# A change to a kernel

A Trainium2 kernel in raw Bass. Each change is traced through the code before it is run; then its result is given, and at the end why.

## The inputs

From the reference program:

~~~python
D_MODEL = 1024
BATCH = 1
SEQ = 256
DEPTH = 2
CHUNK = 64
Q_BLOCK = 128
EPS = 1e-6
ML_HEADS = 4
ML_HD = 256
ML_W = ML_HEADS * ML_HD
ML_CONV = 4
GLA_HEADS = 4
GLA_DK = 64
GLA_DV = 128
GLA_WK = GLA_HEADS * GLA_DK
GLA_W = GLA_HEADS * GLA_DV
GLA_RANK = 16
GLA_TAU = 16.0
DSA_HEADS = 4
DSA_HD = 128
DSA_W = DSA_HEADS * DSA_HD
IDX_HEADS = 8
IDX_DIM = 64
TOPK_MAX = 256
REL_BUCKETS = 32
REL_MAX_DIST = 128
D_MIX = ML_W + GLA_W + DSA_W
COLUMN_LAYOUT = (
    ('ml_q', ML_W), ('ml_k', ML_W), ('ml_v', ML_W), ('ml_o', ML_W), ('ml_z', ML_W),
    ('ml_i', ML_HEADS), ('ml_f', ML_HEADS),
    ('gla_q', GLA_WK), ('gla_k', GLA_WK), ('gla_v', GLA_W), ('gla_a', GLA_RANK), ('gla_r', GLA_W),
    ('dsa_q', DSA_W), ('dsa_k', DSA_W), ('dsa_v', DSA_W), ('dsa_z', DSA_W),
    ('idx_q', IDX_HEADS * IDX_DIM), ('idx_k', IDX_DIM), ('idx_w', IDX_HEADS),
)
N_IN = sum(width for _, width in COLUMN_LAYOUT)
DEPTH_2 = 1
D_FF = 2816
A_HEADS = 8
A_HEAD_DIM = 64
def setup_inputs(seed=0):
    out = dict(first_inputs(seed))
    for name, value in second_inputs(seed + 1).items():
        if name != "x":
            out[name + "_2"] = value
    return out
def setup_inputs(seed=0):
    import zlib
    import numpy as np
    out = dict(_drawn_inputs(seed))
    spreads = {}
    factors = {'ml_conv_b': 6.504,
     'ml_b_i': 64.0,
     'ml_norm_g': 4.247,
     'gla_b_a': 8.0,
     'gla_norm_g': 6.184,
     'dsa_q_g': 8.0,
     'dsa_k_g': 8.0,
     'rel_bias': 3.843,
     'ffn1_norm_2': 3.202,
     'mix_norm_2': 3.166,
     'gmlp_ln_g_2': 8.0,
     'gmlp_ln_b_2': 51.002,
     'gmlp_b_s_2': 4.285,
     'b_gate_2': 8.0,
     'ffn2_norm_2': 3.488}
    for name, (base, spread) in spreads.items():
        noise = np.random.default_rng([zlib.crc32(name.encode()), seed]).standard_normal(out[name].shape)
        drawn = base * np.exp(spread * noise) if base else spread * noise
        out[name] = jnp.asarray(drawn.astype(out[name].dtype))
    for name, factor in factors.items():
        out[name] = (out[name] * factor).astype(out[name].dtype)
    return out
~~~

## The kernel

This version passes the check below. Parts that the changes do not touch are left out, as marked.

~~~python
from contextlib import ExitStack
import numpy as np
import concourse.bass as bass
from concourse import mybir
F32 = mybir.dt.float32
F32R = mybir.dt.float32r
I32 = mybir.dt.int32
ALU = mybir.AluOpType
ACT = mybir.ActivationFunctionType
AX_X = mybir.AxisListType.X
P = 128
D = 1024
T = 256
# ... lines 14 to 16 left out
RAW = 5
RING = 5
SLOT = 1024
R_IK, R_IQ, R_DQ, R_DK, R_GQ, R_GK, R_GV, R_DV = 1, 2, 6, 8, 10, 12, 14, 16
R_MQ, R_MV, R_DZ, R_GR, R_MO, R_MZ, R_END = 18, 34, 38, 42, 46, 54, 62
DQ_SLOT = 6
MQ_SLOT = 26
GATED = R_END - R_DZ
# ... lines 25 to 30 left out
FFN_SLOTS = 3 * FFN_TILES
MIX_IN_SLOTS, GATE_SLOTS, BRANCH_SLOTS, MIX_OUT_SLOTS = 20, 16, 8, 8
FFN1_AT = LAYERS * LAYER_SLOTS
MIX_AT = FFN1_AT + FFN_SLOTS
BRANCH_AT = MIX_AT + MIX_IN_SLOTS + GATE_SLOTS
# ... lines 36 to 58 left out
def on_vector(p):
    if p < 0:
        return p in (-RING, -RING + 1)
    if p < LAYER_SLOTS:
        if p == 8:
# ... lines 64 to 74 stand in the diff
C_SEL = C_LEV + (LEVELS - 1) * P
C_CAUS = C_SEL + 4 * P
C_END = C_CAUS + 3 * P
HOT = 384
YS = 4
V_G, V_MG, V_GG, V_DQ, V_DK, V_GAINS = 0, 8, 16, 20, 21, 22
V_CW, V_CB, V_GB, V_BI, V_BF, V_WA = 22, 86, 102, 104, 105, 106
# ... lines 82 to 84 left out
NEG = -1e30
BARRED, TAKEN = -1e38, -3e38
# ... lines 87 to 98 left out
def build(nc, d, out):
    ctx = ExitStack()
    with ctx:
        def sb(name, shape, dt=F32):
            return ctx.enter_context(nc.sbuf_tensor(name, shape, dt))
        def sem(name):
            return ctx.enter_context(nc.semaphore(name))
        raw = sb("raw", [P, RAW, SLOT])
        ring = sb("ring", [P, RING, 2, SLOT], F32R)
        const = sb("const", [P, C_END])
# ... lines 109 to 118 left out
        rms = sb("rms", [P, 1024])
# ... lines 120 to 122 left out
        score = sb("score", [P, 384])
        top8 = sb("top8", [P, 16])
        kf = sb("kf", [P, 16])
        qf = sb("qf", [P, 16])
# ... lines 127 to 133 stand in the diff
        gb = sb("gb", [P, 2, T])
        gs = sb("gs", [P, 3, 512])
        qke = sb("qke", [P, 2, 2, 2, T])
        gat = sb("gat", [P, 1536])
        gv = sb("gv", [P, 2, 512])
        ca = sb("ca", [P, 2, T])
        ex = sb("ex", [P, 4, T])
        mq = sb("mq", [P, 8, T])
# ... lines 142 to 144 left out
        rden = sb("rden", [P, T])
# ... lines 146 to 160 left out
        relu4 = lg[:, :, :].rearrange("p a t -> p (a t)").rearrange("p (h n) -> p h n", h=4)
# ... lines 162 to 166 left out
        hot = emr[0:64, :, :].rearrange("p a t -> p (a t)")[:, 0:HOT]
        hot_r = ys[0:64, 2, :, :].rearrange("p a t -> p (a t)")[:, 0:HOT]
        rb_r, rb_hi = ys[0:64, 3, 0, 0:4], ys[0:64, 3, 0, 8:12]
        rows_r = ys[0:64, 0, :, :].rearrange("p a t -> p (a t)")
        dtok = y[:, 0:8, :].rearrange("p a t -> p (a t)").rearrange("p (r n) -> p r n", r=4)
# ... lines 172 to 177 stand in the diff
        ident = const[:, C_ID:C_ID + P]
        ones = const[:, C_ONE:C_ONE + P]
        tri = const[:, C_TRI:C_TRI + P]
        names = """g_in const_in par_in par2_in rb_in bias_ps bias_sb bias_out bias_in pads hi y_hi y_lo x_f x_hi b_hi b_lo rest_in tap
        dve_steps act_steps pool_steps slots_used evac gated
        sq ssq var0 rms0 u_hi u_lo early xs_free sq_sum rms_last last_f x_g ffn_t ffn_u x_lo gatef gateln arow gateT gateT_ev iwT iwT_ev rows dec_d dec_e dec_m emr_in
        gl_ps gl_x gl_abs gl_ln gl_cum lev_d lev_e lev_q lev_k lev_ps lev_ev levx_ev
        gout gout_ev gsq gssq gvar grms idx_ps idx_relu idx_used pen
        dsq dvar drms k_scaled tokT dqk_in rows_hi rows_lo bias_r pick_in dl_ps dl dl_max dl_e dl_p dT dT_ev dpv dpv_ev
        conv_out conv_e mqk_in ms mp mnum hj hsq hssq hvar hrms
        sum_out x_new ffn_e ffn_h a_ps a_max a_e a_p a_T a_T_ev a_pv a_pv_ev
        at_done wT_in wT_cut ln_in ge_t ge_e ge_done ln_v ln_r vln sg sg_done mo_e merged stored""".split()
        S = {n: sem(n) for n in names}
        slot_in = [sem(f"slot_in{s}") for s in range(RAW)]
        lo = [sem(f"lo{s}") for s in range(RAW)]
# ... lines 193 to 197 left out
        def _(sp):
            def fetch(g, slot):
                p = g % LAYER_SLOTS
                if g < FFN1_AT and DQ_SLOT <= p < DQ_SLOT + 8:
                    first, q = slot - (p - DQ_SLOT) % 4, (p - DQ_SLOT) % 4
                    src = d["w"][first:first + 4, :, 2 * P * q:2 * P * (q + 1)].rearrange("j p n -> p j n")
                    sp.dma_start(raw[:, g % RAW, :].rearrange("p (j n) -> p j n", j=4), src)\
                        .then_inc(slot_in[g % RAW], 16)
                else:
                    sp.dma_start(raw[:, g % RAW, :], d["w"][slot]).then_inc(slot_in[g % RAW], 16)
# ... lines 208 to 216 left out
            sp.dma_start(const[:, C_LEV:], d["const"][:, C_LEV:]).then_inc(S["rest_in"], 16)
# ... lines 218 to 226 left out
            for g in range(RAW, TOTAL_SLOTS):
                sp.wait_ge(lo[g % RAW], g // RAW)
# ... lines 229 to 239 left out
        def _(pool):
            def split(p, reg=0, per=0):
# ... lines 242 to 251 stand in the diff
            pool.wait_ge(S["rb_in"], 64)
            pool.tensor_copy(hot_r, hot)
            pool.tensor_copy(rb_hi, rb[:])
            pool.tensor_copy(rb_r[0:32, :], rb[0:32, :]).then_inc(S["bias_r"], 1)
            pool.wait_ge(S["bias_r"], 1)
            pool.tensor_tensor(rb_r[32:64, :], rb[32:64, :], rb_hi[32:64, :].bitcast(F32), ALU.subtract)\
                .then_inc(S["bias_r"], 1)
            pool.wait_ge(S["bias_r"], 2)
# ... lines 260 to 262 left out
            for it in range(LAYERS):
# ... lines 264 to 282 left out
                def clear_rows():
                    pool.wait_ge(S["slots_used"], it * LAYER_SLOTS + 1)
                    pool.memset(rows_r.bitcast(F32), 0.0).then_inc(S["rows_hi"], 1)
# ... lines 286 to 314 left out
        def _(act):
# ... lines 316 to 321 left out
            def inverse_root(n, v, r, ready, count, done):
                act.wait_ge(ready, count)
                step(act.activation(r, v, ACT.Ln))
                act.activation(r, r, ACT.Exp, scale=-0.5).then_inc(done, 1)
# ... lines 326 to 328 left out
            def split(p, reg=0, per=0):
# ... lines 330 to 332 left out
                act.wait_ge(slot_in[g % RAW], reg * (16 * per // RAW) + 16 * (g // RAW + 1))
                act.activation(ring[:, g % RING, 0, :], raw[:, g % RAW, :], ACT.Copy).then_inc(S["hi"], 1)
# ... lines 335 to 364 left out
            act.dma_start(const[:, 0:C_LEV], d["const"][:, 0:C_LEV]).then_inc(S["const_in"], 16)
            early(None, par, V_G, range(4, KT))
            act.dma_start(par[:, V_MG:], d["par"][0][:, V_MG:]).then_inc(S["par_in"], 16)
            split(-RING + 2)
            squares(0)
# ... lines 370 to 376 stand in the diff
                split(p)
            for it in range(LAYERS):
                act.wait_ge(S["par_in"], it * 16 + 16)
                def row_results():
# ... lines 381 to 384 left out
                    act.activation(iwr[0:8, :], rows[96:104, :], ACT.Copy).then_inc(S["evac"], 1)
                def early_result(r):
                    act.wait_ge(S["early"], it * EARLY + r + 1)
                    act.sem_inc(S["evac"], 1)
                def evacuate(r):
                    act.wait_ge(S["slots_used"], it * LAYER_SLOTS + slots_until(r))
                    src = ps[r % 4]
# ... lines 392 to 401 left out
                    elif r < R_MV:
                        m = r - R_MQ
                        if m >= 2:
                            act.wait_ge(S["mqk_in"], it * 16 + (m - 1))
                        ins = act.activation(ca[:, m % 2, :], src[:, 0:T], ACT.Identity,
                                             scale=par[:, V_CW + 4 * m + 3:V_CW + 4 * m + 4],
                                             bias=par[:, V_CB + m:V_CB + m + 1])
                    elif r < R_DZ:
                        m = r - R_MV
                        if m == 0:
                            act.wait_ge(S["lev_ps"], it * (LEVELS + 1) + LEVELS + 1)
# ... lines 413 to 423 stand in the diff
                    step(act.activation(gate[0:4, G_E, :], gate[0:4, G_E, :], ACT.Exp, scale=-1.0))
                    act.activation(gate[0:4, G_E, :], gate[0:4, G_E, :], ACT.Ln, bias=1.0).then_inc(S["gateln"], 1)
# ... lines 426 to 435 left out
                def forget_softplus():
                    act.wait_ge(S["gl_abs"], it + 1)
                    step(act.activation(gs[:, 1, :], gs[:, 1, :], ACT.Exp, scale=-1.0))
                    act.activation(gs[:, 1, :], gs[:, 1, :], ACT.Ln, bias=1.0).then_inc(S["gl_ln"], 1)
                def decay_top(h):
                    act.wait_ge(S["rows"], it * 4 + h + 1)
                    act.activation(emr[:, h, :], ps[6 + h % 2][:, T:2 * T], ACT.Exp, scale=-1.0).then_inc(S["emr_in"], 1)
                def decay(h):
                    act.wait_ge(S["dec_d"], it * 4 + h + 1)
                    act.activation(dec[:, h, :], dec[:, h, :], ACT.Exp, scale=-1.0).then_inc(S["dec_e"], 1)
                def level_exp(lv):
# ... lines 447 to 449 left out
                    n, half = 1 << lv, 1 << (lv - 1)
                    dst = gs[:, 2, :].rearrange("p (m n) -> p m n", n=n)
                    src = gs[:, 1, :].rearrange("p (m n) -> p m n", n=n)
# ... lines 453 to 455 left out
                def across():
                    act.wait_ge(S["lev_ps"], it * (LEVELS + 1) + LEVELS + 1)
                    for e in range(2):
                        act.activation(gax[:, e, :, :].rearrange("p a t -> p (a t)"), ps[6 + e][:, 0:T],
                                       ACT.Copy).then_inc(S["levx_ev"], 1)
                def dsa_square(w, tt):
                    if w:
                        act.wait_ge(S["evac"], it * R_END + R_DK + tt + 1)
                    else:
                        act.wait_ge(S["tokT"], it * 4 + 2)
                    for h in range(4):
                        c = 8 * w + 4 * tt + h
                        out = sqs[:, c * P:(c + 1) * P] if w else dtok[:, tt, h * P:(h + 1) * P]
                        ins = act.activation(out, dtok[:, 2 * w + tt, h * P:(h + 1) * P], ACT.Square,
                                             accum_out=kf[:, c:c + 1])
                    ins.then_inc(S["dsq"], 1)
                def dsa_across(w, c):
                    act.wait_ge(S["tokT"], it * 4 + 2 * w + c + 1)
                    dst = dqk[:, 4 * w + 2 * c:4 * w + 2 * c + 2, :].rearrange("p a t -> p (a t)")
# ... lines 475 to 478 left out
                    ins.then_inc(S["dqk_in"], 1)
                def rows_hi():
                    act.wait_ge(S["arow"], it * 3 + 3)
                    act.wait_ge(S["rows_hi"], it * 2 + 1)
                    act.activation(rows_r[0:4, :], gate[0:4, G_M:G_FM + 1, :].rearrange("p r t -> p (r t)"), ACT.Copy)\
                        .then_inc(S["rows_hi"], 1)
                def gla_square():
                    act.wait_ge(S["dl"], it * 3 + 3)
# ... lines 487 to 489 left out
                def ml_square(g):
                    act.wait_ge(S["gated"], it * GATED + (R_MO - R_DZ + 4 * g + 4))
                    act.activation(mq[:, 4 * g:4 * g + 4, :].rearrange("p a t -> p (a t)"),
# ... lines 493 to 499 stand in the diff
                    act.dma_start(par[:], d["par"][it + 1]).then_inc(S["par_in"], 16)
                def load_bias():
                    act.wait_ge(S["bias_out"], 16)
                    for u, (h0, nh, n, first) in enumerate(((0, 4, P, T - 1), (0, 2, T, P - 1), (2, 2, T, P - 1))):
                        src = bass.AP(bias_rows, h0 * P * HOT + first, [[HOT - 1, P], [P * HOT, nh], [1, n]])
                        act.dma_start(biasm[:, u, :].rearrange("p (h n) -> p h n", h=nh), src)\
                            .then_inc(S["bias_in"], 16)
                def dsa_exp(u):
                    act.wait_ge(S["dl_max"], it * 3 + u + 1)
# ... lines 509 to 516 stand in the diff
                    act.activation(pT[:, u, :], ps[4 + u % 2][:, :], ACT.Copy).then_inc(S["dT_ev"], 1)
                def dsa_out(g):
                    act.wait_ge(S["dpv"], it * 2 + g + 1)
                    act.activation(y[:, 4 + 2 * g:6 + 2 * g, :].rearrange("p a t -> p (a t)"), ps[4 + g][:, :],
                                   ACT.Copy, scale=0.5).then_inc(S["dpv_ev"], 1)
                def gla_outs():
                    act.wait_ge(S["gout"], it + 1)
                    for c in range(2):
                        act.activation(y[:, 2 * c:2 * c + 2, :].rearrange("p a t -> p (a t)"), ps[6 + c][:, :],
                                       ACT.Copy).then_inc(S["gout_ev"], 1)
                def gla_root():
                    log_and_exp()
# ... lines 529 to 535 stand in the diff
                        act.wait_ge(S["slots_used"], it * LAYER_SLOTS + (IN_SLOTS + i - YS + 1))
                    act.activation(ys[:, i % YS, 0, :], y[:, i, :], ACT.Copy).then_inc(S["y_hi"], 1)
                def ml_root(g):
                    log_and_exp()
                    inverse_root(it, var[:, 0:512], rms[:, 0:512], S["hvar"], it * 2 + g + 1, S["hrms"])
# ... lines 541 to 634 left out
            def m_evacuate(r):
                done = MIX_AT + (r + 1 if r < 8 else 12 if r < 10 else 16 if r < 12 else r + 5)
                act.wait_ge(S["slots_used"], done)
                src = ps[r % 4]
# ... lines 639 to 644 left out
                else:
                    c, dst = r - 16, mq if r < 24 else dqk
                    ins = act.activation(dst[:, c % 8, :], src[:, 0:T], ACT.Tanh, scale=0.5,
                                         bias=gains2[:, U_B + c:U_B + c + 1])
                ins.then_inc(S["evac"], 1)
# ... lines 650 to 657 stand in the diff
                if h >= 2:
                    act.wait_ge(S["a_pv"], h - 1)
                act.activation(pml[:, h % 2, :], ps[7][:, 0:384], ACT.Copy).then_inc(S["a_T_ev"], 1)
# ... lines 661 to 664 left out
            def gelu_tanh(c):
                act.wait_ge(S["ge_t"], c + 1)
                act.activation(gs[:, c % 2, :], gs[:, c % 2, :], ACT.Tanh, scale=GELU_B).then_inc(S["ge_e"], 1)
            def branch_hi(k):
# ... lines 669 to 673 left out
                act.activation(branch(k, 0), branch_in(k), ACT.Copy).then_inc(S["b_hi"], 1)
# ... lines 675 to 704 left out
            def merged(n):
# ... lines 706 to 730 left out
        def _(dve):
            step = Steps(dve, S["dve_steps"])
            tt, ts, stt = dve.tensor_tensor, dve.tensor_scalar, dve.scalar_tensor_tensor
            def flat(ap):
                return ap.rearrange("p a t -> p (a t)")
            def refine(v, r):
                step(tt(v, v, r, ALU.mult))
                step(tt(v, v, r, ALU.mult))
                step(stt(r, v, -3.0, r, ALU.add, ALU.mult))
            def mean_square(dst, src, n, done):
                ts(dst, src, 1.0 / n, EPS, ALU.mult, ALU.add).then_inc(done, 1)
# ... lines 742 to 794 left out
            def update_x(n, slots, by):
                for b in range(4):
# ... lines 797 to 800 left out
                    dst = flat(x[:, 2 * b:2 * b + 2, :])
# ... lines 802 to 820 left out
            for it in range(LAYERS):
                def rows_lo():
# ... lines 823 to 830 left out
                def evacuated(r):
                    dve.wait_ge(S["evac"], it * R_END + r + 1)
# ... lines 833 to 856 left out
                def index_sum(p):
                    for e in range(2):
                        h = 2 * p + e
                        dve.wait_ge(S["idx_relu"], it * 8 + h + 1)
                        for k, (a, b) in enumerate(((0, P), (P, 3 * P))):
                            src, w = ps[4 + e][:, a:b], iw[:, k, h:h + 1]
# ... lines 863 to 871 left out
                def forget_abs():
                    dve.wait_ge(S["gl_x"], it + 1)
                    stt(gs[:, 1, :], gs[:, 0, :], -1.0, gs[:, 0, :], ALU.mult, ALU.max).then_inc(S["gl_abs"], 1)
# ... lines 875 to 885 left out
                def top(rounds):
                    for _ in range(rounds):
                        dve.max(top8[:, 0:8], score[:, 0:P])
                        step(dve.max(top8[:, 8:16], score[:, P:3 * P]))
# ... lines 890 to 896 stand in the diff
                    ts(dec[:, h, T:3 * P], ps[6 + h % 2][:, P:T], aT[:, 1, h:h + 1], 0.0, ALU.subtract, ALU.max)\
# ... lines 898 to 915 stand in the diff
                    ref = b[:, :, :, half - 1:half].broadcast_to((P, 2, T // n, n))
                    if lv >= 3:
# ... lines 918 to 930 left out
                def level_take(lv):
                    if lv == 0:
                        dve.wait_ge(S["lev_ps"], it * (LEVELS + 1) + 1)
                    n, half = (1 << lv, (1 << lv) // 2) if lv else (P, 0)
# ... lines 935 to 937 left out
                    for e in range(2):
                        src = ps[6 + e][:, :].rearrange("p (a m n) -> p a m n", a=4, n=n)[:, :, :, half:]
                        dst = gat4[:, e, :, :].rearrange("p a (m n) -> p a m n", n=n)[:, :, :, half:]
# ... lines 941 to 950 left out
                def dsa_logit(u):
                    dve.wait_ge(S["bias_in"], it * 48 + 48)
                    dve.wait_ge(S["dl_ps"], it * 3 + u + 1)
                    nh, n = (4, P) if u == 0 else (2, T)
                    pen = score[:, 0:P] if u == 0 else score[:, P:3 * P]
                    for q in range(nh):
                        at = slice(q * n, (q + 1) * n)
                        f = q if u == 0 else 4 + 2 * (u - 1) + q
                        ins = stt(lg[:, u, at], ps[4 + u % 2][:, at], qf[:, f:f + 1], biasm[:, u, at],
                                  ALU.mult, ALU.add)
                    ins.then_inc(S["dl"], 1)
                    dve.wait_ge(S["dl"], it * 3 + u + 1)
# ... lines 963 to 970 stand in the diff
                    c = 0 if u == 0 else 2 + 2 * u
                    step(dve.reciprocal(lsum[:, c:c + nh], lsum[:, c:c + nh]))
                    L = lg[:, u, :].rearrange("p (h n) -> p h n", h=nh)
                    r = lsum[:, c:c + nh].rearrange("p (h o) -> p h o", o=1).broadcast_to((P, nh, n))
                    tt(L, L, r, ALU.mult).then_inc(S["dl_p"], 1)
# ... lines 976 to 986 left out
                def convolve(m):
                    evacuated(R_MQ + m)
                    w = par[:, V_CW + 4 * m:V_CW + 4 * m + 4]
                    dst = ca[:, m % 2, :]
# ... lines 991 to 1001 left out
                            step(ins)
                    ins.then_inc(S["conv_out"], 1)
# ... lines 1004 to 1010 stand in the diff
                    stt(pml[:, h % 2, :], ps[6][:, 0:384], 1.0 / 64, dec[:, h, :], ALU.mult, ALU.mult)\
                        .then_inc(S["mp"], 1)
# ... lines 1013 to 1023 left out
                def ml_norm(g):
                    dve.wait_ge(S["hrms"], it * 2 + g + 1)
                    refine(var[:, 0:512], rms[:, 0:512])
                    for i in range(4):
                        k = 4 * g + i
                        ins = stt(y[:, 8 + k, :], y[:, 8 + k, :], gains[:, V_MG + k:V_MG + k + 1],
                                  rms[:, i // 2 * T:(i // 2 + 1) * T], ALU.mult, ALU.mult)
                    step(ins)
                def output_gate(r):
# ... lines 1033 to 1046 stand in the diff
                jobs = {8: [(index_columns,), (index_sum, 0)], 9: [(index_sum, 1)],
                        10: [(forget_abs,), (rows_lo,), (index_sum, 2)],
                        11: [(gate_columns,), (index_sum, 3), (bar,)], 12: [(forget_scan,), (layer_gains,)],
                        13: [(decay, 0), (top, 1)], 14: [(decay, 1), (top, 1)],
                        15: [(decay, 2), (top, 1)], 16: [(decay, 3), (level_distance, 1), (top, 1), (dsa_mean, 1)],
                        17: [(top, 1)], 18: [(dsa_factors, 1), (top, 1)], 19: [(top, 1)],
                        20: [(top, 1)], 22: [(dsa_mean, 0), (penalty,)], 23: [(dsa_factors, 0)],
                        24: [(dsa_logit, 0)], 25: [(dsa_logit, 1)], 26: [(dsa_scale, 0)],
                        27: [(dsa_scale, 1), (dsa_logit, 2)], 29: [(dsa_scale, 2)],
                        30: [(gla_mean,)],
                        44: [(ml_weight, 0)], 45: [(ml_weight, 1)], 46: [(ml_divide, 0)],
                        47: [(ml_weight, 2)], 48: [(ml_divide, 1), (gla_norm, 0)], 49: [(ml_weight, 3)],
# ... lines 1059 to 1064 left out
                def early_result(r):
                    dve.wait_ge(S["slots_used"], it * LAYER_SLOTS + (r + 1))
                    if r == 0:
                        times_factor(rows[0:104, :], 0, 1.0)
                    elif r < R_IQ:
                        times_factor(ik[:], r, 1.0)
                    else:
                        times_factor(iq[:, r - R_IQ, :], r % 4, 0.125)
                if it == 0:
                    dve.wait_ge(S["bias_sb"], 4)
# ... lines 1075 to 1110 left out
            def ffn(at, n, h_done, y_done, last):
# ... lines 1112 to 1115 left out
                def up(f, slot):
# ... lines 1117 to 1161 left out
                        split(p)
            ffn(FFN1_AT, 2, 0, LAYERS * OUT_SLOTS, False)
# ... lines 1164 to 1174 stand in the diff
                step(dve.reciprocal(lsum[:, c:c + 2], lsum[:, c:c + 2]))
                ts(lg[:, h % 2, 0:P], lg[:, h % 2, 0:P], lsum[:, c:c + 1], None, ALU.mult)
                ts(lg[:, h % 2, P:384], lg[:, h % 2, P:384], lsum[:, c + 1:c + 2], None, ALU.mult)\
                    .then_inc(S["a_p"], 1)
            def gelu_in(c):
                dve.wait_ge(S["evac"], LAYERS * R_END + (12 if c < 2 else 16))
                src = gv[:, c, :] if c < 2 else flat(y[:, 2 * c - 4:2 * c - 2, :])
# ... lines 1182 to 1184 left out
                tt(t, t, src, ALU.mult).then_inc(S["ge_t"], 1)
            def gelu_out(c):
                dve.wait_ge(S["ge_e"], c + 1)
                src = gv[:, c, :] if c < 2 else flat(y[:, 2 * c - 4:2 * c - 2, :])
                t = gs[:, c % 2, :]
                step(stt(src, t, 1.0, src, ALU.add, ALU.mult))
            def layer_stats():
# ... lines 1192 to 1194 left out
                for c in range(2):
                    ins = dve.bn_aggr(rden[:, 16 + 2 * c:18 + 2 * c], rden[:, 8 * c:8 * c + 6])
                step(ins)
# ... lines 1198 to 1215 stand in the diff
                b = gat4[:, 0, pr, :].rearrange("p (o i) -> p o i", o=1).broadcast_to((P, 2, P))
                dst = ps[4 + pr][:, T:2 * T]
                step(tt(dst.rearrange("p (c i) -> p c i", c=2), src, b, ALU.add))
                stt(dst, y[:, pr, :], 0.5, dst, ALU.mult, ALU.mult).then_inc(S["sg_done"], 1)
            def branch_lo(k):
                dve.wait_ge(S["b_hi"], k + 1)
                tt(branch(k, 1), branch_in(k), branch(k, 0).bitcast(F32), ALU.subtract)\
                    .then_inc(S["b_lo"], 1)
            jobs2 = {8: [(softmax, 0), (softmax, 1)], 11: [(softmax_scale, 0), (softmax_scale, 1)],
                     12: [(softmax, 2)], 14: [(softmax_scale, 2), (softmax, 3)],
# ... lines 1226 to 1234 stand in the diff
            def early_result(r):
                dve.wait_ge(S["slots_used"], MIX_AT + r + 1)
                times_factor(dqk[:, r, :], r % 4, 0.125 if r < 4 else 1.0)
# ... lines 1238 to 1242 left out
            for p in range(MIX_AT, MIX_AT + 5):
                split(p)
# ... lines 1245 to 1253 stand in the diff
                split(MIX_AT + p)
            dve.wait_ge(S["evac"], LAYERS * R_END + 32)
# ... lines 1256 to 1264 stand in the diff
                        split_y(mq[:, i, :], i % YS, y_done + i + 1)
                split(BRANCH_AT + n)
# ... lines 1267 to 1284 left out
        def _(pe):
# ... lines 1286 to 1308 left out
                tile_product(bank, 0, slot, xs_part, range(KT // 2, KT), first=False).then_inc(S["slots_used"], 1)
            def first_two(a, b, rhs, ready, b_hi, b_lo, late=False):
                def part(bank, slot, k, wp, xp, start=False, stop=False):
# ... lines 1312 to 1371 left out
            def bias_product():
                pe.wait_ge(S["bias_r"], 2)
# ... lines 1374 to 1382 left out
            for it in range(LAYERS):
                def arrived(j):
                    pe.wait_ge(lo[j % RAW], it * (LAYER_SLOTS // RAW) + (j // RAW + 1))
                def evacuated(r):
                    pe.wait_ge(S["evac"], it * R_END + r + 1)
                def bank_free(r):
# ... lines 1389 to 1395 stand in the diff
                        pe.wait_ge(S["early"], it * EARLY + r - 4 + 1)
                def index_columns():
                    evacuated(0)
# ... lines 1399 to 1410 left out
                def spread_rows(h):
                    if h == 0:
                        pe.wait_ge(S["gateT_ev"], it + 1)
                        pe.wait_ge(S["pick_in"], 1)
                        pe.wait_ge(S["rows_lo"], it + 1)
# ... lines 1416 to 1578 left out
                for p in range(IN_SLOTS):
# ... lines 1580 to 1590 left out
                    else:
                        r = done[0]
                        if r == 2:
                            arrived(p)
                            if it == 0:
                                pe.wait_ge(S["bias_sb"], 1)
                                pe.wait_ge(S["const_in"], 16)
                            around_squares(2, p, it)
                        elif r > 1:
                            bank_free(r)
                            arrived(p)
                            tile_product(r % 4, 0, p, xs_part, freed=(r == EARLY - 1)).then_inc(S["slots_used"], 1)
                        if r == 1:
                            arrived(0)
                            first_two((0, 0), (1, 1), xs_part, early_ready(it),
                                      lambda: pe.wait_ge(S["hi"], it * LAYER_SLOTS + 2), lambda: arrived(1), it == 0)
# ... lines 1607 to 1615 left out
            def here(n):
                pe.wait_ge(lo[n % RAW], n // RAW + 1)
# ... lines 1618 to 1623 left out
                tile_product(3, 0, at + 3, xs_part).then_inc(S["slots_used"], 1)
# ... lines 1625 to 1633 left out
                    tile_product(2 * (f % 2), 0, slot, xs_part).then_inc(S["slots_used"], 1)
# ... lines 1635 to 1637 left out
                    tile_product(2 * (f % 2) + 1, 0, slot + 1, xs_part).then_inc(S["slots_used"], 1)
# ... lines 1639 to 1759 left out
    half, exact = 16, 8
# ... lines 1761 to 1820 left out
    both = in_tiles(np.concatenate([a["w_branch_attn_2"][0], a["w_branch_gmlp_2"][0]], 0))
# ... lines 1822 to 1841 left out
    ln = np.concatenate([a["gmlp_ln_g_2"][0], a["gmlp_ln_b_2"][0]])
# ... lines 1843 to 1856 left out
~~~

## The check

Each version is built for the chip and then run in the instruction-level simulator with its race detector on. The run must end, and the outputs must be finite and agree with the reference within bounds. A version can fail by a data race, a semaphore race, a deadlock, NaN or inf, wrong values, a read of memory that it has not written, or a refusal by the build. The simulator fills memory that was never written with NaN and refuses most reads of bytes that still belong to an earlier tile.

## Change 1, to the kernel above

~~~diff
--- before.py
+++ after.py
@@ -64,11 +64,11 @@
             return True
         if p < EARLY + 2:
             return p == 3
-        return p >= 44 and p % 3 == 0
+        return p >= 54 and p % 3 == 0
     if FFN1_AT <= p < MIX_AT or p >= FFN2_AT:
         f = p - FFN1_AT if p < MIX_AT else p - FFN2_AT
         return f % 2 == 1 and f < FFN_SLOTS - 4
-    return p % 3 == 0 and p not in range(MIX_AT, MIX_AT + 5)
+    return p % 3 == 0 and p >= MIX_AT + 9 and p != BRANCH_AT + 6
 LEVELS = 8
 C_ID, C_ONE, C_TRI = 0, P, 2 * P
 C_LEV = 3 * P
@@ -127,7 +127,7 @@
         dqk = sb("dqk", [P, 8, T])
         dv = sb("dv", [P, 2, 512])
         lg = sb("lg", [P, 3, 512])
-        lmax = sb("lmax", [P, 16])
+        lmin = sb("lmin", [P, 16])
         lsum = sb("lsum", [P, 16])
         gq = sb("gq", [P, 2, T])
         gk = sb("gk", [P, 2, T])
@@ -172,6 +172,10 @@
         ps = [ctx.enter_context(nc.psum_tensor(f"ps{b}", [P, 512], F32)) for b in range(8)]
         var_ps, rms_ps = ps[7][:, 0:T], ps[7][:, T:2 * T]
         cum_ps = ps[5][:, :].rearrange("p (c t) -> p c t", c=2)
+        def dvar_ps(w):
+            return ps[R_DK % 4 if w else R_GV % 4][:, T:T + 8]
+        def dfac_ps(w):
+            return ps[R_DK % 4 if w else R_GV % 4][:, T + 8:T + 16]
         def xn_ps(k):
             return ps[4 + k // 2][:, k % 2 * T:(k % 2 + 1) * T]
         bias_rows = nc.dram_tensor("bias_rows", [4, P, HOT], F32)
@@ -242,10 +246,10 @@
                 g = p + RING
                 if not on_vector(p):
                     pool.wait_ge(S["hi"], reg * per + (g + 1))
-                    for a in range(0, SLOT, SLOT // 2):
-                        half = slice(a, a + SLOT // 2)
-                        last = pool.tensor_tensor(ring[:, g % RING, 1, half], raw[:, g % RAW, half],
-                                                  ring[:, g % RING, 0, half].bitcast(F32), ALU.subtract)
+                    for a in range(0, SLOT, SLOT // 4):
+                        part = slice(a, a + SLOT // 4)
+                        last = pool.tensor_tensor(ring[:, g % RING, 1, part], raw[:, g % RAW, part],
+                                                  ring[:, g % RING, 0, part].bitcast(F32), ALU.subtract)
                     last.then_inc(lo[g % RAW], 1)
             pool.memset(ke[:, :, :, :].rearrange("p b a t -> p (b a t)"), 0.0).then_inc(S["pads"], 1)
             pool.memset(pick[:, :, :].rearrange("p h n -> p (h n)").bitcast(F32), 0.0).then_inc(S["pads"], 1)
@@ -370,7 +374,7 @@
             split(-RING + 3)
             for h in range(4):
                 act.wait_ge(S["bias_ps"], h + 1)
-                act.activation(relu4[:, h, :], ps[4 + h][:, 0:HOT], ACT.Copy).then_inc(S["bias_sb"], 1)
+                act.activation(relu4[:, h, :], ps[4 + h][:, 0:HOT], ACT.Copy, scale=-1.0).then_inc(S["bias_sb"], 1)
             act.wait_ge(S["bias_sb"], 4)
             act.dma_start(bias_rows.ap().rearrange("h p n -> p h n"), relu4).then_inc(S["bias_out"], 16)
             for p in range(-RING + 4, 0):
@@ -413,11 +417,13 @@
                         ins = act.activation(mv[:, m % 2, m // 2 * 512:(m // 2 + 1) * 512], src[:, :], ACT.Copy)
                     else:
                         m = r - R_DZ
-                        if m >= 4:
-                            act.wait_ge(S["gated"], it * GATED + m - 3)
+                        if R_MO <= r < R_MZ:
+                            dst = src[:, T:2 * T]
                         else:
-                            act.wait_ge(S["mqk_in"], it * 16 + 16)
-                        ins = act.activation(ex[:, m % 4, :], src[:, 0:T], ACT.Tanh, scale=0.5)
+                            dst = ex[:, m % 4, :]
+                            if m >= 4:
+                                act.wait_ge(S["gated"], it * GATED + m - 3)
+                        ins = act.activation(dst, src[:, 0:T], ACT.Tanh, scale=0.5)
                     ins.then_inc(S["evac"], 1)
                 def gate_softplus():
                     act.wait_ge(S["gatef"], it + 1)
@@ -493,7 +499,7 @@
                                    y[:, 8 + 4 * g:12 + 4 * g, :].rearrange("p a t -> p (a t)"), ACT.Square)\
                         .then_inc(S["hsq"], 1)
                 def dsa_root(w):
-                    inverse_root(it, kf[:, 8 * w:8 * w + 8], qf[:, 8 * w:8 * w + 8], S["dvar"], it * 2 + 2 - w,
+                    inverse_root(it, dvar_ps(w), qf[:, 8 * w:8 * w + 8], S["dvar"], it * 2 + 2 - w,
                                  S["drms"])
                 def load_parameters():
                     act.wait_ge(S["mqk_in"], it * 16 + 16)
@@ -509,8 +515,8 @@
                     for q in range(4 if u == 0 else 2):
                         n = P if u == 0 else T
                         c = q if u == 0 else 2 + 2 * u + q
-                        ins = act.activation(lg[:, u, q * n:(q + 1) * n], lg[:, u, q * n:(q + 1) * n], ACT.Exp,
-                                             bias=lmax[:, c:c + 1], accum_out=lsum[:, c:c + 1])
+                        ins = act.activation(lg[:, u, q * n:(q + 1) * n], lg[:, u, q * n:(q + 1) * n], ACT.Exp, scale=-1.0,
+                                             bias=lmin[:, c:c + 1], accum_out=lsum[:, c:c + 1])
                     ins.then_inc(S["dl_e"], 1)
                 def dsa_turned(u):
                     act.wait_ge(S["dT"], it * 3 + u + 1)
@@ -529,7 +535,8 @@
                     inverse_root(it, var[:, :], rms[:, :], S["gvar"], it + 1, S["grms"])
                 def silu_tanh(m):
                     act.wait_ge(S["conv_out"], it * 16 + m + 1)
-                    act.activation(ex[:, m % 4, :], ca[:, m % 2, :], ACT.Tanh, scale=0.5).then_inc(S["conv_e"], 1)
+                    act.activation(ps[(R_MQ + m) % 4][:, T:2 * T], ca[:, m % 2, :], ACT.Tanh, scale=0.5)\
+                        .then_inc(S["conv_e"], 1)
                 def y_tile(i):
                     act.wait_ge(S["gated"], it * GATED + (i + 5 if i < 4 else i - 3 if i < 8 else i + 9))
                     if i >= YS:
@@ -650,8 +657,8 @@
             def softmax_exp(h):
                 act.wait_ge(S["a_max"], h + 1)
                 for a, b, c in ((0, P, 2 * (h % 2)), (P, 3 * P, 2 * (h % 2) + 1)):
-                    ins = act.activation(lg[:, h % 2, a:b], lg[:, h % 2, a:b], ACT.Exp,
-                                         bias=lmax[:, c:c + 1], accum_out=lsum[:, c:c + 1])
+                    ins = act.activation(lg[:, h % 2, a:b], lg[:, h % 2, a:b], ACT.Exp, scale=-1.0,
+                                         bias=lmin[:, c:c + 1], accum_out=lsum[:, c:c + 1])
                 ins.then_inc(S["a_e"], 1)
             def turned(h):
                 act.wait_ge(S["a_T"], h + 1)
@@ -890,7 +897,7 @@
                         dve.match_replace(score[:, 0:P], top8[:, 0:8], score[:, 0:P], TAKEN)
                         step(dve.match_replace(score[:, P:3 * P], top8[:, 8:16], score[:, P:3 * P], TAKEN))
                 def penalty():
-                    step(ts(score[:], score[:], (BARRED + TAKEN) / 2, NEG, ALU.is_gt, ALU.mult))
+                    step(ts(score[:], score[:], (BARRED + TAKEN) / 2, -NEG, ALU.is_gt, ALU.mult))
                 def decay(h):
                     dve.wait_ge(S["emr_in"], it * 4 + h + 1)
                     ts(dec[:, h, 0:T], ps[6 + h % 2][:, 0:T], aT[:, 0, h:h + 1], 0.0, ALU.subtract, ALU.max)
@@ -898,18 +905,21 @@
                         .then_inc(S["dec_d"], 1)
                 def dsa_mean(w):
                     dve.wait_ge(S["dsq"], it * 4 + 4 - 2 * w)
-                    v = kf[:, 8 * w:8 * w + 8]
-                    mean_square(v, v, P, S["dvar"])
+                    if w == 0:
+                        evacuated(R_GV)
+                    mean_square(dvar_ps(w), kf[:, 8 * w:8 * w + 8], P, S["dvar"])
                 def dsa_factors(w):
                     dve.wait_ge(S["drms"], it * 2 + 2 - w)
-                    r = qf[:, 8 * w:8 * w + 8]
-                    refine(kf[:, 8 * w:8 * w + 8], r)
+                    r, v, rp = qf[:, 8 * w:8 * w + 8], dvar_ps(w), dfac_ps(w)
+                    step(tt(v, v, r, ALU.mult))
+                    step(tt(v, v, r, ALU.mult))
+                    step(stt(rp, v, -3.0, r, ALU.add, ALU.mult))
                     if w:
                         k = dtok[:, 2:4, :].rearrange("p a (h n) -> p (a h) n", h=4)
-                        tt(k, k, r.rearrange("p (h o) -> p h o", o=1).broadcast_to((P, 8, P)), ALU.mult)\
+                        tt(k, k, rp.rearrange("p (h o) -> p h o", o=1).broadcast_to((P, 8, P)), ALU.mult)\
                             .then_inc(S["k_scaled"], 1)
                     else:
-                        step(ts(r, r, -0.5 * float(P) ** -0.5, None, ALU.mult))
+                        step(ts(r, rp, 0.5 * float(P) ** -0.5, None, ALU.mult))
                 def level_distance(lv):
                     n, half = 1 << lv, 1 << (lv - 1)
                     b = gb[:, :, :].rearrange("p c (m n) -> p c m n", n=n)
@@ -963,8 +973,7 @@
                     L = lg[:, u, :].rearrange("p (h n) -> p h n", h=nh)
                     step(tt(L, L, pen.rearrange("p (o n) -> p o n", o=1).broadcast_to((P, nh, n)), ALU.add))
                     c = 0 if u == 0 else 2 + 2 * u
-                    step(dve.tensor_reduce(lmax[:, c:c + nh], L, AX_X, ALU.max))
-                    ts(lmax[:, c:c + nh], lmax[:, c:c + nh], -1.0, None, ALU.mult).then_inc(S["dl_max"], 1)
+                    dve.tensor_reduce(lmin[:, c:c + nh], L, AX_X, ALU.min).then_inc(S["dl_max"], 1)
                 def dsa_scale(u):
                     dve.wait_ge(S["dl_e"], it * 3 + u + 1)
                     nh, n = (4, P) if u == 0 else (2, T)
@@ -1004,7 +1013,7 @@
                 def conv_silu(m):
                     dve.wait_ge(S["conv_e"], it * 16 + m + 1)
                     dst = mq[:, m, :] if m < 8 else mk[:, m - 8, :]
-                    stt(dst, ex[:, m % 4, :], 1.0, ca[:, m % 2, :], ALU.add, ALU.mult).then_inc(S["mqk_in"], 1)
+                    stt(dst, ps[(R_MQ + m) % 4][:, T:2 * T], 1.0, ca[:, m % 2, :], ALU.add, ALU.mult).then_inc(S["mqk_in"], 1)
                 def ml_weight(h):
                     dve.wait_ge(S["ms"], it * 4 + h + 1)
                     dve.wait_ge(S["dec_m"], it * 4 + h + 1)
@@ -1033,14 +1042,14 @@
                     evacuated(r)
                     if r == R_DZ:
                         dve.wait_ge(S["dpv_ev"], it * 2 + 2)
-                    e = ex[:, (r - R_DZ) % 4, :]
+                    e, up = ex[:, (r - R_DZ) % 4, :], ps[r % 4][:, T:2 * T]
                     if R_MO <= r < R_MZ:
                         i = 8 + r - R_MO
-                        ins = stt(y[:, i, :], e, 1.0, y[:, i, :], ALU.add, ALU.mult)
+                        ins = stt(y[:, i, :], up, 1.0, y[:, i, :], ALU.add, ALU.mult)
                     else:
                         i = 4 + r - R_DZ if r < R_GR else r - R_GR if r < R_MO else 8 + r - R_MZ
-                        step(stt(e, e, 1.0, ps[r % 4][:, 0:T], ALU.add, ALU.mult))
-                        ins = tt(y[:, i, :], y[:, i, :], e, ALU.mult)
+                        step(stt(up, e, 1.0, ps[r % 4][:, 0:T], ALU.add, ALU.mult))
+                        ins = tt(y[:, i, :], y[:, i, :], up, ALU.mult)
                     ins.then_inc(S["gated"], 1)
                 def y_tile(i):
                     split_y(y[:, i, :], i % YS, it * OUT_SLOTS + (i + 1))
@@ -1164,11 +1173,10 @@
             def softmax(h):
                 dve.wait_ge(S["a_ps"], h + 1)
                 L = lg[:, h % 2, 0:384]
-                step(tt(L, ps[4 + h % 2][:, 0:384], const[:, C_CAUS:C_CAUS + 384], ALU.add))
+                step(stt(L, ps[4 + h % 2][:, 0:384], -1.0, const[:, C_CAUS:C_CAUS + 384], ALU.mult, ALU.subtract))
                 c = 2 * (h % 2)
-                dve.tensor_reduce(lmax[:, c:c + 1], L[:, 0:P], AX_X, ALU.max)
-                step(dve.tensor_reduce(lmax[:, c + 1:c + 2], L[:, P:384], AX_X, ALU.max))
-                ts(lmax[:, c:c + 2], lmax[:, c:c + 2], -1.0, None, ALU.mult).then_inc(S["a_max"], 1)
+                dve.tensor_reduce(lmin[:, c:c + 1], L[:, 0:P], AX_X, ALU.min)
+                dve.tensor_reduce(lmin[:, c + 1:c + 2], L[:, P:384], AX_X, ALU.min).then_inc(S["a_max"], 1)
             def softmax_scale(h):
                 dve.wait_ge(S["a_e"], h + 1)
                 c = 2 * (h % 2)
@@ -1198,18 +1206,18 @@
                 for c in range(2):
                     ins = ts(var[:, 2 + c:3 + c], rden[:, 17 + 2 * c:18 + 2 * c], 0.25, EPS, ALU.mult, ALU.add)
                 ins.then_inc(S["ln_v"], 1)
-            def layer_norm():
+            def layer_factor():
                 dve.wait_ge(S["ln_r"], 1)
                 step(dve.reciprocal(rms[:, 0:2], rms[:, 0:2]))
                 refine(var[:, 2:4], rms[:, 0:2])
                 step(ts(rms[:, 0:2], rms[:, 0:2], -0.25, None, ALU.mult))
+            def layer_norm(c):
                 dve.wait_ge(S["ln_in"], 32)
                 ln = qe[:, :, :, :].rearrange("p a b t -> p (a b t)")
-                for c in range(2):
-                    step(ts(gv[:, c, :], gv[:, c, :], rden[:, 16 + 2 * c:17 + 2 * c], rms[:, c:c + 1],
-                            ALU.subtract, ALU.mult))
-                    step(tt(gv[:, c, :], gv[:, c, :], ln[:, 0:512], ALU.mult))
-                    tt(gv[:, c, :], gv[:, c, :], ln[:, 512:1024], ALU.add).then_inc(S["vln"], 1)
+                step(ts(gv[:, c, :], gv[:, c, :], rden[:, 16 + 2 * c:17 + 2 * c], rms[:, c:c + 1],
+                        ALU.subtract, ALU.mult))
+                step(tt(gv[:, c, :], gv[:, c, :], ln[:, 0:512], ALU.mult))
+                tt(gv[:, c, :], gv[:, c, :], ln[:, 512:1024], ALU.add).then_inc(S["vln"], 1)
             def spatial(pr):
                 dve.wait_ge(S["sg"], pr + 1)
                 src = ps[4 + pr][:, 0:T].rearrange("p (c i) -> p c i", c=2)
@@ -1226,9 +1234,9 @@
                      16: [(softmax_scale, 3), (softmax, 4), (gelu_in, 0), (gelu_in, 1)],
                      18: [(softmax_scale, 4), (softmax, 5), (gelu_out, 0)],
                      20: [(softmax_scale, 5), (softmax, 6), (gelu_out, 1), (layer_stats,)],
-                     22: [(softmax_scale, 6), (softmax, 7)],
+                     22: [(softmax_scale, 6), (softmax, 7), (layer_factor,)], 23: [(layer_norm, 0)],
                      24: [(softmax_scale, 7), (gelu_in, 2)], 25: [(gelu_in, 3), (gelu_out, 2)],
-                     26: [(gelu_out, 3), (layer_norm,)],
+                     26: [(layer_norm, 1), (gelu_out, 3)],
                      30: [(spatial, 0), (spatial, 1)], 32: [(spatial, 2), (spatial, 3)]}
             for k, p in enumerate((17, 21, 25, 28, 35, 35, 35, 35)):
                 jobs2.setdefault(p, []).append((branch_lo, k))
@@ -1245,9 +1253,9 @@
             for r in range(4, 7):
                 early_result(r)
             norm_lo(LAYERS, gains2, U_MIX)
+            early_result(7)
             for p in range(MIX_AT + 5, MIX_AT + M_EARLY):
                 split(p)
-            early_result(7)
             for p in range(M_EARLY, MIX_IN_SLOTS + GATE_SLOTS):
                 for job, *which in jobs2.get(p, ()):
                     job(*which)
@@ -1256,9 +1264,10 @@
             y_done = LAYERS * OUT_SLOTS + FFN_TILES
             def merge(n):
                 dve.wait_ge(S["slots_used"], BRANCH_AT + n + 1)
-                stt(mq[:, n, :], mq[:, n, :], 1.0, ps[n % 4][:, 0:T], ALU.add, ALU.mult)
-                step(stt(dqk[:, n, :], dqk[:, n, :], 1.0, ps[n % 4][:, T:2 * T], ALU.add, ALU.mult))
-                tt(mq[:, n, :], mq[:, n, :], dqk[:, n, :], ALU.add).then_inc(S["merged"], 1)
+                a, g = ps[n % 4][:, 0:T], ps[n % 4][:, T:2 * T]
+                stt(dqk[:, n, :], dqk[:, n, :], 1.0, g, ALU.add, ALU.mult)
+                step(stt(a, mq[:, n, :], 1.0, a, ALU.add, ALU.mult))
+                tt(mq[:, n, :], a, dqk[:, n, :], ALU.add).then_inc(S["merged"], 1)
             for n in range(KT):
                 if n == KT - 1:
                     for i in range(YS):
@@ -1389,7 +1398,7 @@
                     if r - 4 >= R_DZ:
                         pe.wait_ge(S["gated"], it * GATED + r - 4 - R_DZ + 1)
                     elif R_MQ <= r - 4 < R_MV:
-                        pe.wait_ge(S["conv_out"], it * 16 + r - 4 - R_MQ + 1)
+                        pe.wait_ge(S["mqk_in"], it * 16 + r - 4 - R_MQ + 1)
                     elif r - 4 >= EARLY:
                         evacuated(r - 4)
                     elif r >= 4:
~~~

### Trace

1. Hunks in order.
 - `on_vector`: fewer low-half splits go to DVE (54 instead of 44; in the mix only from MIX_AT+9, without BRANCH_AT+6).
 - `lmax` is renamed `lmin`.
 - New `dvar_ps(w)` and `dfac_ps(w)`: w=1 gives bank 8%4=0, w=0 gives bank 14%4=2, columns 256..263 and 264..271.
 - Pool split goes in quarters.
 - Bias copy gets scale -1.
 - The R_MO tanh goes to its own bank's upper half, and the `mqk_in` wait is gone.
 - `dsa_root` reads PSUM. Both softmax exps use scale -1.
 - `silu_tanh` and `conv_silu` use bank (18+m)%4, upper half.
 - `penalty` changes sign. `dsa_mean`, `dsa_factors` and the max/min reductions are rewritten.
 - `output_gate` goes through `up`. The mix softmax is negated. `layer_norm` is split in two. `early_result(7)` moves up. `merge` works in PSUM. `bank_free` waits on `mqk_in` for conv results.

2. Who produces `lo` for slots 44..53? Pool's loop uses `if not on_vector(p)`, and DVE's split uses the same predicate, so each slot keeps one producer. Pool waits `hi` at g+1, and ACT increments `hi` at each split. `then_inc(lo...)` sits on the fourth quarter. Each Q7 core runs its shares in order and the increment needs all cores, so it covers the earlier three.

3. Can `early_result(7)` before the splits deadlock? It waits slots_used MIX_AT+8, so PE needs slots MIX_AT+0..7. The new predicate gives DVE nothing below MIX_AT+9 in the mix, so no slot PE needs there waits behind this DVE wait. Closed by `p >= MIX_AT + 9`.

4. Signs of the DSA logits. After the two multiplies v = v·r², and `rp` = (v-3)r, about -2r. Before, q had -2r·(-0.5)P^-0.5, which is positive. Now `ts(r, rp, 0.5 * ...)` gives -r·P^-0.5. K keeps -2r as before. Bias rows are negated by scale -1. The penalty is +1e30 where score > -2e38 and 0 for TAKEN. So L is the exact negative. `ALU.min` gives lmin = -max, and exp(-L + lmin) is exp(logit - max). The barred term is exp(-1e30), which is 0. Values hold.

5. Mix softmax: `stt(L, ps, -1.0, const, mult, subtract)` gives -ps - caus, again the negative. The two reductions write separate columns, and the second carries `a_max`. DVE is strict FIFO, and the removed negation was the only DVE reader of the results. ACT waits `a_max`.

6. Operand legality. VectorE may take one tensor input from PSUM.
 - `tt(v,v,r)` has r in SBUF. `stt(rp,v,-3.0,r)` has one. `tt(k,k,rp)` has one.
 - `stt(up,e,1.0,ps)` has one, and `tt(y,y,up)` has one.
 - In `merge`, each of the three has one (g; a; a).
 - `conv_silu` has ps and `ca`.
 All are fp32 writes, and none is on Pool. Legal.

7. Merge ordering. `dqk` is written without a step of its own, then `step(stt(a,...))`. The step waits for the later DVE instruction, behind the first in FIFO, so both have landed. The last `tt` reads `a` and increments `merged`, so the bank stays in use until `merged`. PE's wait for that bank is left out.

8. Conv bank life. For m=0 the bank is 18%4=2. ACT evacuates 0:T to `ca`, `convolve` works, ACT writes ps[2][:,256:512] after `conv_out`, and DVE reads after `conv_e`. PE's r=22 reuses bank 2 and now waits `mqk_in` it*16+1, carried by that read. Middle m=8: bank 2, r=30 waits it*16+9. Last m=15: r=33, bank 1, r=37 waits 16. No overlap.

9. Does that wait close a cycle? ACT's evacuation of m+2 already waits `mqk_in` m+1, so `conv_silu(m)` must precede `convolve(m+2)` on DVE. PE now needs it at m+4. The job positions are left out. A cycle would need DVE to block, directly or through another engine, on PE work behind tile m+4 before `conv_silu(m)`. No printed line shows one.

10. `ex` without the `mqk_in` wait. `silu_tanh` no longer writes `ex`. In layer 1, m=0 writes ex[0], last read by layer 0's m=20 gate. ACT waits slots_used for r=38. PE's r=22 in layer 1 waited `mqk_in` 17, which DVE issues after layer 0's gates. Ordered. For R_MZ, m=16 waits gated 13, past the m=4 reader of ex[0]. R_GR keeps its waits.

11. R_MO. ACT writes bank r%4 upper half, increments `evac`, and DVE waits `evacuated(r)`. PE's r+4 waits `gated`. r=46: bank 2, reused by r=50 after gated 9. In the other gates `up` is in the same bank, under the same protection where the layer has a tile r+4.

12. `dvar_ps(0)`, bank 2. `evacuated(R_GV)` puts DVE after PE's r=14 and ACT's read of it. The next writer is r=18, at slot 26, whose visible wait is `evacuated(14)`. DVE uses the bank in jobs 22 and 23, and ACT reads it in `dsa_root(0)`. What holds PE at slot 26? It must be level or logit work waiting on DVE. Those PE lines (1416 to 1578) are left out, so this stays open.

13. `dvar_ps(1)`, bank 0. r=8 is evacuated, since `dsa_square` waits for it. r=12 also uses bank 0, at slot 16, and ACT evacuates it. `dsa_mean(1)` has no `evacuated(12)` and runs last at job 16, after `decay(3)`, which waits `emr_in` 4. If ACT evacuates r=12 before `decay_top(3)`, that count orders it; ACT's job order is unprinted. The next user, r=16, starts at slot 22, while `dsa_factors(1)` is job 18 and feeds `k_scaled`, which the transposes need. An unordered pair here would be a bank conflict.

14. Layer norm split. `layer_factor` at 22 needs `ln_r`, and `ln_v` was raised at 20, so ACT can serve it unless its root sits behind `gelu_tanh(2)`, fed by DVE job 24. That order is left out. `layer_norm(0)` at 23 follows `gelu_out` 0 and 1 and `layer_stats`. `vln` still rises twice, c=0 first.

15. Weighing. Algebra, operands, split producers and the moved early result close. The riskiest accesses are the tiny statistics in banks 0 and 2, beside tiles r=12 and r=18. The added `evacuated(R_GV)` closes the front of w=0, and `emr_in` plausibly closes the front of w=1. The remaining threats are a bank race there, then a cycle through `ln_r` or `mqk_in`. No printed line proves either, so the forecast is a pass with moderate confidence.

Verdict before the run: it passes the check (chance of passing: 68 in 100).

### Result

The version failed with a data race.

~~~text
PsumBankConflict: PSUM bank conflict (core 0): DVE WRITE(ps0) and the earlier PE WRITE(ps0) both use PSUM bank 0, partitions 0-31, and nothing orders them: the earlier instruction is PE instruction #353 and engine DVE is only synchronized with PE instructions through #329.
Prior Instruction I-7551 :  PE Matmult out=[dt.float32@ps0_set:[[512, 128], [1, 256]]] in=[dt.float32r@xs_set+3584:[[4096, 128], [1, 256]], dt.float32r@ring_set+3968:[[10240, 128], [1, 128]]] start_tensor_calc=False stop_tensor_calc=True tile_size=(128, 128) tile_position=(0, 0)  update:S[slots_used]++1
Current Instruction I-4882 : DVE TensorScalarPtr wait:S[dsq]>=2 out=[dt.float32@ps0_set+256:[[512, 128], [1, 8]]] in=[dt.float32@kf_set+8:[[16, 128], [1, 8]], 0.0078125, 0.000001] op0=AluOpType.mult reverse0=False op1=AluOpType.add reverse1=False apply_transpose=False is_tensor_scalar_addr=False is_scalar_tensor_tensor=False is_tensor_tensor_scan=False negate_second_output=False  update:S[dvar]++1
~~~

## Trying a fix

Step 13 found it: `dsa_mean(1)`, waiting `dsq` 2, writes `ps0+256` unordered against PE #353, likely r=12's last matmul; DVE is synchronized only through #329. A repair can place that write after r=12's evacuation. Waiting at `dsa_mean` also covers `dsa_factors(1)`.

~~~diff
--- before.py
+++ after.py
@@ -906,6 +906,5 @@
                 def dsa_mean(w):
                     dve.wait_ge(S["dsq"], it * 4 + 4 - 2 * w)
-                    if w == 0:
-                        evacuated(R_GV)
+                    evacuated(R_GK if w else R_GV)
                     mean_square(dvar_ps(w), kf[:, 8 * w:8 * w + 8], P, S["dvar"])
                 def dsa_factors(w):
~~~

`evacuated(R_GK)` waits `evac` 13, past both PE's write and ACT's read of bank 0 for r=12; every later statistic access follows. The new risk is a cycle, if ACT runs `dsa_root(1)` before it evacuates r=12. The two-slot gap to `dsa_factors(1)` makes that unlikely. A hidden conflict in bank 2 with r=18 also remains possible, so confidence is moderate. Chance of passing: 76 in 100.

The patched version passed the check.

The run confirms that `evacuated(R_GK if w else R_GV)` cures the race and closes no cycle; the patched version was not run on a chip. The message bears out that PE #353 belongs to r = 12: `ring_set+3968` lies in the low half of ring slot 1, and slot 16, which step 13 gives for r = 12, is 1 modulo `RING`. The order of `dsa_root(1)` and the evacuation of r = 12 was a guess at left-out lines. The patch gives up any overlap of DVE's work after `dsa_mean(1)` with that evacuation. On the printed lines, `bank_free(16)` still names no wait for the last use of bank 0 in `dsa_factors(1)`, and `bank_free(18)` names none for the last use of bank 2 in `dsa_factors(0)`; both orders rest on left-out lines.

## Why change 1 failed

Before the change, `dsa_mean(1)` wrote its mean into `kf` in SBUF, where no matmul could collide.

The deciding rule is in the Trainium skill's PSUM page: two engines must not touch one bank and quadrant at once, even at disjoint columns. Where the accesses overlap in time, a chip raises `PSUM_COLLISION` and the VectorE write is mostly dropped.

The trace in hindsight. Step 13 found the exact place and then let it go. It leaned on "If ACT evacuates r=12 before `decay_top(3)`, that count orders it", and step 15 turned this into "plausibly closes".

The printed code gave no such order. `decay_top` waits for `rows`, a different PE product, and neither it nor `dsq` names r = 12. The added `if w == 0: evacuated(R_GV)` covered only the other half, while job 16 stands beside the tile of slot 16. That asymmetry should have weighed against a pass.

Step 12 was right to stay open. `bank_free(18)` waits only for the evacuation of r = 14, and the printed lines show no wait for `dsa_factors(0)`. The patched version passed with that part unchanged, so the check found no race there; the order likely comes from left-out lines.

To carry over. When small statistics move from SBUF into the spare columns of a PSUM bank, list every access that another engine makes to that bank in the same quadrants. Require an order, by a wait or a chain of waits, that puts the previous tile's matmul and evacuation before the first access, and one that holds the next tile until the last access.
